# A change to a kernel

A Trainium2 kernel in raw Bass. Each change is traced through the code before it is run; then its result is given, and at the end why.

## The inputs

From the reference program:

~~~python
D_MODEL = 1024
BATCH = 1
SEQ = 512
DEPTH = 2
D_MIX = D_MODEL
MLA_HEADS = 4
MLA_NOPE = 128
MLA_ROPE = 64
MLA_V = 128
MLA_Q_RANK = 256
MLA_KV_RANK = 128
MLA_WIDTH = MLA_HEADS * MLA_V
ROPE_BASE = 10000.0
Q_BLOCK = 128
RWKV_WIDTH = D_MIX - MLA_WIDTH
RWKV_HEAD = 64
RWKV_HEADS = RWKV_WIDTH // RWKV_HEAD
DECAY_LORA = 64
AAA_LORA = 64
GATE_LORA = 128
GN_EPS = 64e-5
D_FF = 2816
CONV_W = 3
EPS = 1e-6
MLA_SIZES = (MLA_Q_RANK, MLA_KV_RANK, MLA_ROPE)
RWKV_SIZES = (RWKV_WIDTH, RWKV_WIDTH, RWKV_WIDTH, DECAY_LORA, DECAY_LORA, AAA_LORA, AAA_LORA, GATE_LORA)
MLA_IN = MLA_Q_RANK + MLA_KV_RANK + MLA_ROPE
RWKV_IN = 3 * RWKV_WIDTH + 2 * DECAY_LORA + 2 * AAA_LORA + GATE_LORA
D_IN = MLA_IN + RWKV_IN
kernel_name = 'hybrid_mla_rwkv7_convffn_adaln_encoder'
~~~

The reference program's inputs, by name, type and shape:

~~~text
x: float32 [1, 512, 1024]
c: float32 [1, 1024]
positions: int32 [1, 512]
ada_w: float32 [2, 1024, 6144]
ada_b: float32 [2, 6144]
w_in: float32 [2, 1024, 2368]
mla_q_norm: float32 [2, 256]
mla_w_uq: float32 [2, 256, 768]
mla_kv_norm: float32 [2, 128]
mla_w_ukv: float32 [2, 128, 1024]
mla_out_norm: float32 [2, 512]
rwkv_mu: float32 [2, 2, 1920]
rwkv_w0: float32 [2, 2, 512]
rwkv_w2: float32 [2, 2, 64, 512]
rwkv_a0: float32 [2, 2, 512]
rwkv_a2: float32 [2, 2, 64, 512]
rwkv_g2: float32 [2, 128, 512]
rwkv_k_k: float32 [2, 512]
rwkv_k_a: float32 [2, 512]
rwkv_r_k: float32 [2, 8, 64]
rwkv_gn_g: float32 [2, 512]
rwkv_gn_b: float32 [2, 512]
w_out: float32 [2, 1024, 1024]
ffn_w_up: float32 [2, 1024, 5632]
ffn_conv_w: float32 [2, 3, 2816]
ffn_conv_b: float32 [2, 2816]
ffn_w_down: float32 [2, 2816, 1024]
final_norm: float32 [1024]
~~~

## The kernel

This version passes the check below. Parts that the changes do not touch are left out, as marked.

~~~python
import numpy as np
import concourse.bass as bass
from concourse import mybir
from contextlib import ExitStack
F32 = mybir.dt.float32
F32R = mybir.dt.float32r
I32 = mybir.dt.int32
ALU = mybir.AluOpType
ACT = mybir.ActivationFunctionType
AX = mybir.AxisListType
P = 128
DM, SEQ, DEPTH = 1024, 512, 2
# ... lines 13 to 17 left out
RB = RW // P
C = 64
NCH = SEQ // C
NM = 4 * NCH
# ... lines 22 to 26 left out
NPROJ = 19
NTILE = NPROJ + KD
# ... lines 29 to 45 left out
class Steps:
    def __init__(self, sem, names):
        self.sem, self.names, self.turn = sem, names, 0
        self.index = {n: i for i, n in enumerate(names)}
        assert len(self.index) == len(names)
    def one(self, name):
        assert self.names[self.turn % len(self.names)] == name, (name, self.names[self.turn % len(self.names)])
        self.turn += 1
        return 1
    def at(self, name, rnd):
        return (rnd + 1) * len(self.names) + (self.index[name] + 1)
    def before(self, name, rnd):
        return rnd * len(self.names) + (self.index[name] + 1)
def trunk(nc, x, c, pos, cst, prm, tiles, mlp, ada, mlaw, lora, out):
    ctx = ExitStack()
    with ctx:
# ... lines 62 to 67 left out
        def steps(name, names):
            return Steps(ctx.enter_context(nc.semaphore(name)), names)
# ... lines 70 to 94 left out
        WORK, WORK_R = two_names("work", 24224)
# ... lines 96 to 104 left out
        at = lambda t, b: t[:, bass.ds(b * SEQ, SEQ)]
# ... lines 106 to 142 left out
        RAW = view(WORK, 4096, 4, SEQ)
# ... lines 144 to 162 left out
        XT = [view(WORK, 10240 + 1024 * p, 2, NCH, C) for p in range(2)]
        XD = view(WORK, 12288, NM, 32)
# ... lines 165 to 167 left out
        LT = WORK[:, 17440:17568]
        XC = WORK[:, 17568:17696]
        XR = WORK[:, 17696:17952]
# ... lines 171 to 207 left out
        spl_a = steps("spl_a", [f"t{k}" for k in range(3)])
        spl_q = steps("spl_q", [f"t{k}" for k in range(3)])
# ... lines 210 to 212 left out
        msp_q = steps("msp_q", ["l0"])
# ... lines 214 to 217 left out
        in_a = steps("in_a", ["raw0", "raw1", "raw2", "raw3", "xw", "xa", "txw", "xg", "txg"])
        in_v = steps("in_v", ["xw1", "xw2", "xa1", "xa2", "xg1", "xg2", "sxg"])
        rkv_a = steps("rkv_a", ["r", "k", "v"])
        rkv_v = steps("rkv_v", ["r1", "r2", "k1", "k2", "v1", "v2"])
        sta_p = steps("sta_p", [f"s{i}" for i in range(7)] + ["perm"])
        sta_a = steps("sta_a", [f"sq{i}" for i in range(7)] + [f"{w}{i}" for w in ("ln", "rs") for i in range(6)])
        sta_v = steps("sta_v", [f"kk{b}" for b in range(4)] + ["kp1", "kp2", "kp3", "kpm0", "kpm1", "qn0", "qn1", "kvn"]
                      + [f"kkn{b}" for b in range(4)])
        att_a = ["qA", "qB", "qp"]
        att_v = ["kA", "kB", "v0", "v1", "rp1", "rp2", "rp3"]
        att_p = ["qA", "qB", "qp", "kA", "kB", "v0", "v1", "perm"]
        for i in range(10):
            if i < 8:
                att_p.append(f"sc{i}")
                att_v += [f"mx{i}", f"nm{i}"]
                att_a.append(f"ex{i}")
            if 1 <= i < 9:
                att_v += [f"rc{i - 1}", f"pn{i - 1}"]
            if i >= 2:
                att_p.append(f"tr{i - 2}")
                att_a.append(f"pt{i - 2}")
            if i in (6, 9):
                att_p.append(f"pv{i // 9}")
            if i in (7, 9):
                att_v.append(f"o{i // 9}")
        att_a, att_v, att_p = steps("att_a", att_a), steps("att_v", att_v), steps("att_p", att_p)
        on_a = steps("on_a", [f"sq{i}" for i in range(4)] + ["ln", "rs"])
        on_p = steps("on_p", [f"s{i}" for i in range(4)])
        on_v = steps("on_v", [f"y{i}" for i in range(4)])
        D2, H2 = range(2), range(2)
        ear_p = steps("ear_p", ["W0", "W1", "A0", "A1"])
        ear_a = steps("ear_a", ["W0", "W1", "l0", "l1", "A0", "A1"])
        pre_a = steps("pre_a", ["Pp0", "Pi0", "Pp1", "Pi1", "f0", "f1"])
        vr_a = steps("vr_a", ["vr"])
        pre_v = steps("pre_v", ["cw0", "cw1"] + [f"{n}{d}" for d in D2 for n in ("z", "zf", "r", "em", "bb", "b")]
                      + [f"{n}{d}" for d in D2 for n in ("kd", "k")])
# ... lines 254 to 263 stand in the diff
        sc_a = steps("sc_a", ["T0", "R0", "SA0", "T1"] + [n for s in range(1, NCH) for n in [f"R{s}"] + ([f"T{s + 1}"] if s < NCH - 1 else []) + [f"SA{s}"]])
        sc_v = steps("sc_v", ["G0", "G1"] + [n for s in range(NCH - 1) for n in [f"S{s}"] + ([f"G{s + 2}"] if s < NCH - 2 else [])])
        tl_p, tl_a = steps("tl_p", ["cen", "GV", "gate"]), steps("tl_a", ["y", "sq", "cp", "ln", "rs"])
        tl_v = steps("tl_v", ["g1", "g2", "gt"])
        lane_v = sem("lane_v")
        up_p = steps("up_p", ["g0", "v0", "g1", "v1"])
        up_a = steps("up_a", ["cv0", "th0", "cv1", "th1"])
        up_v = steps("up_v", [f"{n}{q}" for q in range(2) for n in ("c1", "c2", "s", "a")])
        dnw_p = steps("dnw_p", ["w"])
        down_p = steps("down_p", [f"m{m}" for m in range(KD)])
        passed = {"sp": sem("sp_passed"), "pe": sem("pe_passed"), "dve": sem("dve_passed"), "pool": sem("pool_passed")}
        def settle(eng, name):
            eng.sem_inc(passed[name], 1)
        def credit(eng, mine):
            for s in mine:
                eng.sem_inc(s.sem, len(s.names))
        block = ctx.enter_context(nc.Block())
        @block.sync
        def _(sp):
            sp.dma_start(CACT, c.partition_broadcast(P)).then_inc(c_in, 16)
            for j in range(4):
                sp.dma_start(ADA0[j], ada[j]).then_inc(ada0_in[0], 16)
            sp.dma_start(CST[:, :], cst).then_inc(const_in, 16)
            sp.dma_start(X[:, :].rearrange("p (k t) -> p k t", k=KD), x).then_inc(x_in, 16)
            for j in range(4, 16):
                sp.dma_start(ADA0[j], ada[j]).then_inc(ada0_in[j // 4], 16)
            sp.dma_start(PR[:, :], prm[0]).then_inc(prm_in, 16)
            for s in range(3):
                sp.dma_start(ring[s], tiles[s]).then_inc(ring_in[s], 16)
            sp.dma_start(POS_IN.bitcast(I32), pos.partition_broadcast(P)).then_inc(pos_in, 16)
            def load_tile(l, t):
                sp.wait_ge(tile_done.sem, l * NTILE + t + (3 + 1))
                sp.dma_start(ring[t % 3], tiles[l * NTILE + t + 3]).then_inc(ring_in[t % 3], 16)
            def load_ada(n):
# ... lines 298 to 307 left out
            for l in range(DEPTH):
                if l:
                    sp.wait_ge(up_v.sem, up_v.before("a1", l * (NF // 2)))
# ... lines 311 to 323 left out
                for b in range(RB):
                    for i in range(3):
                        sp.wait_ge(tile_done.sem, l * NTILE + b * 3 + (7 + i + 4))
                        sp.dma_start(ring[(7 + i) % 3], tiles[l * NTILE + b * 3 + (7 + i + 3)]).then_inc(
# ... lines 328 to 332 left out
                for hp in range(HEADS // 2):
                    sp.wait_ge(att_p.sem, att_p.before("v1", l * 2 + hp))
# ... lines 335 to 343 left out
                sp.wait_ge(up_v.sem, up_v.before("a1", l * (NF // 2)))
                sp.dma_start(l_rw, lora[l]).then_inc(lora_in, 16)
                sp.wait_ge(tl_v.sem, tl_v.at("gt", l * RB + RB - 1))
                for t in range(NPROJ, NPROJ + 2):
# ... lines 348 to 350 left out
                for t in range(NPROJ + 2, NTILE - 3):
# ... lines 352 to 354 left out
                for t in range(NTILE - 3, NTILE):
# ... lines 356 to 389 left out
            for s in range(3):
                sp.wait_ge(ring_in[s], 16 * (DEPTH * NTILE // 3 + 1))
# ... lines 392 to 398 left out
        def _(pe):
            credit(pe, [tile_done, nrm_p, sta_p, att_p, on_p, ear_p, bon_p, tri_p, lev_p, sc_p, tl_p, up_p, dnw_p, down_p])
# ... lines 401 to 406 left out
            def own(s, ins, name):
                ins.then_inc(s.sem, s.one(name))
# ... lines 409 to 437 left out
            def rwkv_level(it, b, scan, early):
# ... lines 439 to 442 left out
                for d in D2:
                    for m in range(16 * d, 16 * d + 16):
                        last = pe.transpose(PS[1 + d][0:32, (m % 16) * 32:(m % 16) * 32 + 32], XD[0:32, m, :], ident[0:32, 0:32])
# ... lines 446 to 448 left out
                pe.wait_ge(lev_a.sem, lev_a.at("X1", it))
# ... lines 450 to 458 left out
                pe.wait_ge(lev_a.sem, lev_a.at("T1", it))
                for d in D2:
                    for c in range(NCH):
                        for e in range(2):
                            m = mi(d, e, c)
                            ins = mm(PS[1 + e][64 * e:64 * e + 32, (d * NCH + c) * 32:(d * NCH + c) * 32 + 32], X0T[32:64, m, :],
                                     XD[32:64, m, :], start=True, stop=True)
# ... lines 466 to 471 left out
            def scan_gram(it, s):
# ... lines 473 to 475 left out
                else:
                    pe.wait_ge(sc_v.sem, sc_v.before(f"G{NCH - 1}", it))
# ... lines 478 to 483 left out
            def scan_tokens(it, b, s):
                p = it % 2
                if s:
                    pe.wait_ge(sc_a.sem, sc_a.at(f"T{s - 1}", it))
                else:
                    pe.wait_ge(sc_a.sem, sc_a.before(f"T{NCH - 1}", it))
                    pe.wait_ge(vr_a.sem, vr_a.at("vr", it))
                for d in D2:
                    pe.transpose(PS[7][:, d * P:(d + 1) * P], BK[p][d][:, s, :, :].rearrange("p a t -> p (a t)"), ident)
                o = (V0 + b) * SEQ + C * (s - 1)
                pe.transpose(PS[7][:, 2 * P:3 * P], MIX[:, o:o + P], ident)
                own(sc_p, pe.transpose(PS[7][:, 3 * P:4 * P], VBR[p][:, C * s:C * s + P], ident), f"K{s}")
            def scan_values(it, s):
                pe.wait_ge(sc_v.sem, sc_v.at(f"G{s}", it))
                pe.wait_ge(sc_a.sem, sc_a.at(f"T{s}", it))
                for d, e in pairs:
                    last = mm(corner(PS[0], d, e), GR[s % 3][:, e, d, 0:C], TV[s % 2][:, 1, d, e * C:(e + 1) * C],
                              start=(d == 0), stop=(s == 0), skip_group_check=True)
                own(sc_p, last, f"L{s}")
            def natural(s, d):
                c = s if d == 0 else NCH - 1 - s
                return slice(c * C, (c + 1) * C)
            def scan_state(it, s):
                cur = SM[s % 2]
                pe.wait_ge(sc_v.sem, sc_v.at(f"S{s - 1}", it))
                for d, e in pairs:
                    rows = slice(64 * e, 64 * e + 64)
                    last = mm(corner(PS[0], d, e), ZR[it % 2][d][rows, s, 0, :], cur[rows, d, :], start=False, stop=True, skip_group_check=True)
                own(sc_p, last, f"R{s}")
                for d, e in pairs:
                    rows = slice(64 * e, 64 * e + 64)
                    mm(PS[2][rows, natural(s, d)], cur[rows, d, :], ZR[it % 2][d][rows, s, 1, :], start=False, stop=False, skip_group_check=True)
                if s < NCH - 1:
                    mm(PS[1][:, 2 * P:3 * P], ident, cur.rearrange("p d v -> p (d v)"), start=True, stop=False, skip_group_check=True)
# ... lines 518 to 524 stand in the diff
                    last = mm(corner(PS[1], d, e), XT[it % 2][rows, d, s, :], RHS[rows, d, :], start=(s in (0, NCH - 1) and d == 0), stop=True,
                              skip_group_check=True)
                own(sc_p, last, f"SA{s}")
            def scan_update(it, s):
                pe.wait_ge(sc_a.sem, sc_a.at(f"SA{s}", it))
                t = TV[s % 2]
                if s < NCH - 1:
                    for d, e in pairs:
                        last = mm(corner(PS[1][:, 2 * P:3 * P], d, e), t[:, 0, d, e * C:(e + 1) * C], t[:, 1, d, e * C:(e + 1) * C],
                                  start=False, stop=True, skip_group_check=True)
                    own(sc_p, last, f"S{s}")
                if s == 0:
                    pe.wait_ge(tl_a.sem, tl_a.before("y", it))
                for d, e in pairs:
                    last = mm(PS[2][64 * e:64 * e + 64, natural(s, d)], t[:, 1, d, e * C:(e + 1) * C], GR[s % 3][:, e, d, C:2 * C],
                              start=(s == 0 and d == 0), stop=(s == NCH - 1), skip_group_check=True)
                return last
            def tail_centre(it):
                pe.wait_ge(tl_a.sem, tl_a.at("y", it))
                pe.wait_ge(tl_v.sem, tl_v.before("gt", it))
                own(tl_p, mm(PS[5][:, :], centre, YS, start=True, stop=True), "cen")
            def tail_variance(it):
                pe.wait_ge(tl_a.sem, tl_a.at("sq", it))
                own(tl_p, mm(PS[6][:, :], head_ones, YQ, start=True, stop=True), "GV")
            def tail_gate(it, b):
                pe.wait_ge(tl_a.sem, tl_a.at("ln", it))
                own(tl_p, mm(PS[6][:, :], l_rw[:, b, 2, :], mix(XG), start=True, stop=True), "gate")
            def rwkv_round(l, cur, nxt):
                it, new, old = l * RB + cur, l * RB + nxt, l * RB + cur - 1
                scan, build, trail, early = cur >= 0, nxt < RB, cur > 0, nxt + 1 < RB
                for s in range(NCH):
                    if scan:
                        if s:
                            scan_state(it, s)
# ... lines 559 to 593 left out
                if build:
# ... lines 595 to 597 left out
                    pe.wait_ge(inv_v.sem, inv_v.at("x161", new))
# ... lines 599 to 611 left out
            def project(l, t, bank, part):
                pe.wait_ge(spl_q.sem, l * NTILE + t + (1 + 3))
# ... lines 614 to 616 left out
            def out_start(l, m, first, last):
                if first == 0:
                    pe.wait_ge(spl_q.sem, l * NTILE + NPROJ + m + (1 + 3))
                pe.wait_ge(y_v.sem, y_v.at(f"y{last - 1}", l))
                products(NPROJ + m, OUT_BANK[m], yhk, ylk, first, last)
            for l in range(DEPTH):
                norm_sums(2 * l)
                pe.wait_ge(spl_q.sem, l * NTILE + 2 + 3)
# ... lines 625 to 632 left out
                for b in range(RB):
                    for i in range(3):
                        t, bank = 7 + i, 4 + i
                        pe.wait_ge(spl_q.sem, l * NTILE + b * 3 + (t + 1 + 3))
                        pe.wait_ge(in_v.sem, in_v.at(("xw2", "xa2", "xg2")[i], l))
                        pe.wait_ge(rkv_v.sem, rkv_v.before(("r2", "k2", "v2")[i], l * RB + b))
# ... lines 639 to 648 left out
                for hp in range(HEADS // 2):
# ... lines 650 to 655 left out
                    pe.wait_ge(att_v.sem, att_v.before("o1", it))
                    pe.wait_ge(att_a.sem, att_a.before("pt7", it))
# ... lines 658 to 722 left out
                for m in range(2, KD):
                    pe.wait_ge(spl_q.sem, l * NTILE + NPROJ + m + (1 + 3))
                    if m >= 4:
                        pe.wait_ge(x_ready.sem, x_ready.at(f"x{m - 4}", 2 * l + 1))
                    products(NPROJ + m, OUT_BANK[m % 4], yhk, ylk, 0, KD)
# ... lines 728 to 730 left out
                def up_tile(i, q):
                    pe.wait_ge(up_v.sem, up_v.before(f"a{q}", l * (NF // 2) + i))
                    for half, part in enumerate((msp_q, msp_v)):
# ... lines 734 to 738 left out
                pe.wait_ge(up_v.sem, up_v.before("a0", l * (NF // 2)))
                pe.wait_ge(msp_q.sem, msp_q.at("l0", l * NMLP))
# ... lines 741 to 751 left out
                def down_tile(w, q, first, final):
                    for j, part in enumerate((msp_q, msp_v)):
# ... lines 754 to 773 left out
        def _(act):
            credit(act, [pro_a, nrm_a, in_a, rkv_a, sta_a, att_a, on_a, ear_a, pre_a, vr_a, tri_a, inv_a, lev_a, sc_a, tl_a, up_a, spl_a, y_a, msp_a, act_a])
# ... lines 776 to 786 left out
            def split_tile(l, t):
                act.wait_ge(ring_in[t % 3], (l * (NTILE // 3) + (t // 3 + 1)) * 16)
                F(ring_h[t % 3], ring[t % 3], ACT.Identity).then_inc(spl_a.sem, spl_a.one(f"t{t % 3}"))
            def split_half(q, half):
                F(MW_H[q][:, half], MW_IN[q][:, half], ACT.Identity).then_inc(msp_a.sem, msp_a.one(f"h{half}"))
# ... lines 792 to 800 left out
            def norm(n, h=True, first=0, last_but_one=lambda: None, second_half=lambda: None, before_rows=lambda: None):
# ... lines 802 to 815 left out
                for k in range(KD):
                    act.wait_ge(nrm_v.sem, nrm_v.at(f"t{k}", n))
                    F(hhk(k), hk(k), ACT.Identity, bias=MOD[:, h + k:h + k + 1]).then_inc(nrm_a.sem, nrm_a.one(f"h{k}"))
            def own(s, ins, name):
                ins.then_inc(s.sem, s.one(name))
            def early_decay(it, b):
                act.wait_ge(bon_p.sem, bon_p.before("BON", it))
# ... lines 823 to 825 left out
            def early_shift(it):
                for d in D2:
                    act.wait_ge(ear_a.sem, ear_a.at(f"W{d}", it))
                    own(ear_a, F(LW[d], LW[d], ACT.Identity, bias=ones[:, 0:1]), f"l{d}")
            def early_rate(it, b):
                for d in D2:
                    act.wait_ge(ear_p.sem, ear_p.at(f"A{d}", it))
                    own(ear_a, F(AA[d], facing(PS[5 + d][:, :], d), ACT.Tanh, bias=col(DR, b + DRV["a0h"] + 4 * d), scale=0.5), f"A{d}")
            def grown(it, d):
                act.wait_ge(pre_v.sem, pre_v.at(f"cw{d}", it))
                own(pre_a, F(PP[d], CW[d], ACT.Exp, scale=DECAY / 2), f"Pp{d}")
            def shrunk(it, d):
                act.wait_ge(pre_v.sem, pre_v.at(f"cw{d}", it))
                own(pre_a, F(PI[d], CW[d], ACT.Exp, scale=-DECAY / 2), f"Pi{d}")
            def factor(it, b, d):
                act.wait_ge(ear_a.sem, ear_a.at("A1", it))
                own(pre_a, F(LW[d], AA[d], ACT.Identity, bias=col(DR, b + DRV["ka_c"]), scale=col(DR, b + DRV["ka_h"])), f"f{d}")
            def backward_values(it, b):
                act.wait_ge(sc_p.sem, sc_p.before(f"K{NCH - 1}", max(it - 1, 0)))
                own(vr_a, F(VBR[it % 2][:, C:C + SEQ], mix(V0 + b)[:, ::-1], ACT.Identity), "vr")
            def triangle(it, d):
                act.wait_ge(tri_p.sem, tri_p.at(f"B{d}", it))
                for e in range(2):
                    m = mi(d, e, 0)
                    own(tri_a, F(LB[0:64, m:m + NCH, :], PS[5 + e][0:64, :].rearrange("p (c t) -> p c t", c=NCH), ACT.Identity),
                        f"B{d}{e}")
            sixteen_of = lambda parts, o: XL[parts, o:o + 512].rearrange("p (c r) -> p c r", r=32)[:, :, 0:16]
            lower, upper = slice(0, 64), slice(64, 128)
            def inverse_rows(it):
                act.wait_ge(inv_v.sem, inv_v.at("in", it))
                own(inv_a, F(LL[upper, 512:1024].rearrange("p (a j) -> p a j", j=32)[:, :, 0:16],
                             LL[lower, 512:1024].rearrange("p (a j) -> p a j", j=32)[:, :, 0:16], ACT.Identity), "low")
            def inverse_second(it):
                act.wait_ge(inv_v.sem, inv_v.at("x8", it))
# ... lines 860 to 875 stand in the diff
                scan_state(it, 0)
                if early:
                    triangle(it + 1, 0)
                for e in range(2):
                    act.wait_ge(lev_p.sem, lev_p.at(f"Z{e}", it))
                    rows = slice(64 * e, 64 * e + 32)
                    own(lev_a, F(XT[it % 2][rows, :, :, 32:64], PS[1 + e][rows, :].rearrange("p (d c t) -> p d c t", d=2, c=NCH), ACT.Identity), f"Z{e}")
            def scan_ring(it, s):
                act.wait_ge(sc_p.sem, sc_p.at(f"K{s}", it))
                own(sc_a, F(TV[s % 2].rearrange("p u d x -> p (u d x)"), PS[7][:, :], ACT.Identity), f"T{s}")
            def scan_state(it, s):
                act.wait_ge(sc_p.sem, sc_p.at(f"R{s}" if s else "L0", it))
                own(sc_a, F(RHS.rearrange("p d v -> p (d v)"), PS[0][:, 0:P], ACT.Identity), f"R{s}")
            def scan_solve(it, s):
                act.wait_ge(sc_p.sem, sc_p.at(f"SA{s}", it))
                for e in range(2):
                    rows = slice(64 * e, 64 * e + 64)
                    last = F(TV[s % 2][0:64, 1, :, e * C:(e + 1) * C], PS[1][rows, 0:P].rearrange("p (d v) -> p d v", d=2), ACT.Identity)
                own(sc_a, last, f"SA{s}")
            def tail_take(it):
                act.wait_ge(sc_p.sem, sc_p.at("Y", it))
                act.wait_ge(tl_p.sem, tl_p.before("cen", it))
                own(tl_a, F(YS, PS[2][:, :], ACT.Identity), "y")
            def tail_square(it):
                logs_next()
                act.wait_ge(tl_p.sem, tl_p.at("cen", it))
                own(tl_a, F(YQ, PS[5][:, :], ACT.Square), "sq")
                own(tl_a, F(mix(R0 + it % RB), PS[5][:, :], ACT.Identity), "cp")
            def y_head(l, k):
                F(yhk(k), yk(k), ACT.Identity).then_inc(y_a.sem, y_a.one(f"y{k}"))
            def tail_log(it):
                act.wait_ge(tl_p.sem, tl_p.at("GV", it))
                own(tl_a, F(YQ, PS[6][:, :], ACT.Ln, bias=k_gneps, scale=1.0 / 64), "ln")
# ... lines 909 to 961 left out
            def scaled(bank, dst, j):
                return F(dst, PS[bank][:, :], ACT.Identity, scale=col(DR, DRV["mu_c"] + j))
            for l in range(DEPTH):
# ... lines 965 to 973 left out
                for j in range(4):
                    split_tile(l, j + 2)
                    act.wait_ge(tile_done.sem, l * NTILE + (j + 1 + 3))
                    F(RAW[:, j, :], PS[j][:, :], ACT.Identity).then_inc(in_a.sem, in_a.one(f"raw{j}"))
                if l == 0:
                    trig()
                for j, name in enumerate(("xw", "xa", "xg")):
                    split_tile(l, j + 6)
                    act.wait_ge(tile_done.sem, l * NTILE + (4 + j + 1 + 3))
# ... lines 983 to 989 left out
                for b in range(RB):
                    for i, name in enumerate("rkv"):
                        s = (9 + i) % 3
                        act.wait_ge(ring_in[s], (l * (NTILE // 3) + b + ((9 + i) // 3 + 1)) * 16)
                        F(ring_h[s], ring[s], ACT.Identity).then_inc(spl_a.sem, spl_a.one(f"t{s}"))
                        act.wait_ge(tile_done.sem, l * NTILE + b * 3 + (7 + i + 1 + 3))
                        scaled(4 + i, MIX[:, bass.ds(b * SEQ + 4 * i * SEQ, SEQ)], b * 3 + (3 + i)).then_inc(rkv_a.sem, rkv_a.one(name))
                logs_next()
                for i in range(7):
                    if i >= 2:
                        act.wait_ge(sta_p.sem, sta_p.at(f"s{i - 2}", l))
                    if i < 3:
                        if i == 0:
                            act.wait_ge(in_a.sem, in_a.at("txg", l))
                        src = RAW[:, i, :]
                    else:
                        act.wait_ge(sta_v.sem, sta_v.at(f"kk{i - 3}", l))
                        src = mix(KK0 + i - 3)
                    F(sq[i % 2], src, ACT.Square).then_inc(sta_a.sem, sta_a.one(f"sq{i}"))
# ... lines 1009 to 1015 left out
                for hp in range(HEADS // 2):
                    it = l * 2 + hp
                    act.wait_ge(sta_v.sem, sta_v.at("kkn3", l))
                    act.wait_ge(att_p.sem, att_p.before("pv1", it))
                    for j, (name, dst) in enumerate((("qA", QN[:, 0, :]), ("qB", QN[:, 1, :]), ("qp", QPR))):
                        act.wait_ge(att_p.sem, att_p.at(name, it))
                        F(dst, PS[j][:, :], ACT.Identity, scale=SCALE).then_inc(att_a.sem, att_a.one(name))
                    for i in range(10):
# ... lines 1024 to 1029 left out
                        if i >= 2:
# ... lines 1031 to 1033 left out
                            F(PTb[e][:, :, qb * P:(qb + 1) * P], PS[2 + j % 2][:, :].rearrange("p (a b) -> p a b", a=4),
                              ACT.Identity).then_inc(att_a.sem, att_a.one(f"pt{j}"))
# ... lines 1036 to 1066 left out
                for t in range(NPROJ + 2, NTILE):
                    if t >= NPROJ + 4:
                        square(2 * l + 1, t - NPROJ - 4)
                    split_tile(l, t)
                def first_half():
                    act.wait_ge(tile_done.sem, (l + 1) * NTILE + 3)
# ... lines 1073 to 1075 left out
                with act.Fori(0, NF // 2) as i:
                    it = l * (NF // 2) + i
                    for q in range(2):
# ... lines 1079 to 1083 left out
                        act.wait_ge(up_v.sem, up_v.before(f"s{q}", it))
                        F(CV[q], PS[2 * q][:, :], ACT.Identity, bias=col(PR, i * 2 + (PRM["conv_b"] + q)),
                          scale=col(PR, i * 2 + (PRM["conv_w"] + NF + q))).then_inc(up_a.sem, up_a.one(f"cv{q}"))
                        act.wait_ge(up_v.sem, up_v.at(f"c2{q}", it))
                        act.wait_ge(up_v.sem, up_v.before(f"a{q}", it))
                        F(TH[q], CV[q], ACT.Tanh, scale=0.5).then_inc(up_a.sem, up_a.one(f"th{q}"))
                def split_acts(w, q):
                    for j in range(2):
                        F(ACT_H[q][:, j, :], MIX[:, bass.ds(w * (2 * SEQ) + j * SEQ, SEQ)], ACT.Identity).then_inc(
# ... lines 1093 to 1108 left out
        def _(dve):
            credit(dve, [x_ready, ada_done, pro_v, nrm_v, lay_v, in_v, rkv_v, sta_v, att_v, on_v, pre_v, bon_v, inv_v, sc_v, tl_v, up_v, y_v, msp_v, act_v])
# ... lines 1111 to 1168 left out
            def lanes_ready():
                dve.memset(XL[:, :], 0.0).then_inc(lane_v, 1)
                dve.wait_ge(lane_v, 1)
                dve.tensor_copy(XL[:, :].rearrange("p (a x) -> p a x", x=33)[:, :, 0], ones[:, 0:32]).then_inc(lane_v, 1)
                for p in range(2):
                    dve.memset(VBR[p][:, 0:C], 0.0).then_inc(lane_v, 1)
            def own(s, ins, name):
                ins.then_inc(s.sem, s.one(name))
# ... lines 1177 to 1237 left out
            def inverse_16_first(it):
                dve.wait_ge(inv_v.sem, inv_v.at("x7", it))
                own(inv_v, products(cube(0, 8, 8, 8), square(LL, 256, 8, 8), square(XL, 0, 8, 8), 8, 8, 8), "m8")
                dve.wait_ge(inv_v.sem, inv_v.at("m8", it))
                own(inv_v, dve.tensor_reduce(LT[:, 0:64], LTMP[:, 0:512].rearrange("p (x j) -> p x j", j=8), AX.X, ALU.add), "t8")
            def inverse_16_second(it):
                own(inv_v, dve.tensor_copy(XC[:, 0:64].rearrange("p (a j) -> p a j", a=8), square(XL, 264, 8, 8).rearrange("p j a -> p a j")), "r8")
                dve.wait_ge(inv_v.sem, inv_v.at("r8", it))
                own(inv_v, products(cube(512, 8, 8, 8), XC[:, 0:64].rearrange("p (x j) -> p x j", j=8),
                                    LT[:, 0:64].rearrange("p (x j) -> p x j", j=8), 8, 8, 8), "n8")
            def inverse_16_end(it):
                dve.wait_ge(inv_v.sem, inv_v.at("n8", it))
                own(inv_v, dve.tensor_reduce(square(XL, 8, 8, 8), cube(512, 8, 8, 8), AX.X, ALU.add), "x8")
                dve.wait_ge(inv_v.sem, inv_v.at("x8", it))
                for name, half, o in (("xa", upper, 256), ("xb", lower, 0)):
                    own(inv_v, dve.tensor_copy(XC[half].rearrange("p (c j) -> p c j", c=8), square(XL, o, 8, 16, lower)), name)
            t16, x16 = LT.rearrange("p (c a) -> p c a", c=8), XR.rearrange("p (a j) -> p a j", a=16)
            def inverse_32_first(it):
                dve.wait_ge(inv_a.sem, inv_a.at("low", it))
                dve.wait_ge(inv_v.sem, inv_v.at("xb", it))
                own(inv_v, products(cube(0, 8, 16, 16), square(LL, 512, 16, 16), XC.rearrange("p (c j) -> p c j", c=8), 16, 8, 16), "m16")
            def inverse_32_mid(it):
                dve.wait_ge(inv_v.sem, inv_v.at("m16", it))
                own(inv_v, dve.tensor_reduce(t16, cube(0, 8, 16, 16), AX.X, ALU.add), "t16")
            def inverse_32_second(it):
                dve.wait_ge(inv_a.sem, inv_a.at("rb", it))
                dve.wait_ge(inv_v.sem, inv_v.at("t16", it))
                for h in range(2):
                    nj = 8 + 8 * h
                    own(inv_v, products(cube(512 * h, 8, 8, nj), x16[:, 8 * h:8 * h + 8, 0:nj], t16[:, :, 0:nj], 8, 8, nj), f"n16{h}")
            def inverse_32_end(it):
                for h in range(2):
                    dve.wait_ge(inv_v.sem, inv_v.at(f"n16{h}", it))
                    own(inv_v, dve.tensor_reduce(square(XL, 16 + 8 * h, 8, 8), cube(512 * h, 8, 8, 8 + 8 * h), AX.X, ALU.add), f"x16{h}")
                dve.wait_ge(inv_v.sem, inv_v.at("x161", it))
# ... lines 1273 to 1286 stand in the diff
                    f"G{s}")
            def scan_state(it, s):
                dve.wait_ge(sc_p.sem, sc_p.at(f"S{s}", it))
                own(sc_v, TTT(SM[(s + 1) % 2], PS[1][:, 2 * P:3 * P].rearrange("p (d v) -> p d v", d=2),
                              EM[it % 2][:, :, s].unsqueeze(2).to_broadcast([P, 2, C]), ALU.mult), f"S{s}")
            def tail_norm(it, b):
                dve.wait_ge(tl_p.sem, tl_p.at("gate", it))
                dve.wait_ge(tl_a.sem, tl_a.at("rs", it))
                own(tl_v, STT(YQ, mix(R0 + b), col(PR, b + PRM["gn_g"]), YQ, ALU.mult, ALU.mult), "g1")
                dve.wait_ge(tl_v.sem, tl_v.at("g1", it))
                own(tl_v, STT(YQ, YQ, col(PR, b + PRM["gn_b"]), yk(4 + b), ALU.add, ALU.add), "g2")
                dve.wait_ge(tl_v.sem, tl_v.at("g2", it))
                own(tl_v, TTT(yk(4 + b), YQ, PS[6][:, :], ALU.mult), "gt")
            def y_rest(l, k):
                dve.wait_ge(y_a.sem, y_a.at(f"y{k}", l))
                TTT(ylk(k), yk(k), plain(yhk(k)), ALU.subtract).then_inc(y_v.sem, y_v.one(f"y{k}"))
            def rwkv_round(l, cur, nxt):
                it, new, old = l * RB + cur, l * RB + nxt, l * RB + cur - 1
                scan, build, trail, early = cur >= 0, nxt < RB, cur > 0, nxt + 1 < RB
                for s in range(NCH):
                    if scan and s < NCH - 1:
                        scan_state(it, s)
                    if scan and s < NCH - 2:
                        scan_ring(it, s + 2)
                    if build:
                        if s == 0:
                            if scan:
                                keys(new, nxt, 0)
                            inverse_in(new)
                            inverse_half(new)
                            if scan:
                                keys(new, nxt, 1)
                        if s == 1:
                            if scan:
                                bonus(new, nxt)
                            inverse_8(new, 1, 5)
                        if s == 2:
                            inverse_8(new, 5, 8)
                            inverse_16_first(new)
                        if s == 3:
                            inverse_16_second(new)
                            inverse_16_end(new)
                        if s == 4:
                            bonus_end(new, nxt)
                            inverse_32_first(new)
                        if s == 5:
                            inverse_32_mid(new)
                        if s == 6:
                            inverse_32_second(new)
                        if s == 7:
                            if trail:
                                tail_norm(old, cur - 1)
                            if early:
                                for d in D2:
                                    decay_sum(new + 1, d)
                            inverse_32_end(new)
                            inverse_out(new)
                    if trail and not build:
                        if s in (1, 3):
                            y_rest(l, s - 1)
                            y_rest(l, s)
                        if s == 6:
                            y_rest(l, 4)
                            y_rest(l, 5)
                            tail_norm(old, cur - 1)
                            y_rest(l, KD - 2)
                if build:
                    scan_ring(new, 0)
                    if early:
                        if scan:
# ... lines 1357 to 1364 stand in the diff
                    scan_ring(new, 1)
            def norm_rows(n, sc, sh):
                def rest(k):
                    dve.wait_ge(nrm_a.sem, nrm_a.at(f"h{k}", n))
                    STT(hlk(k), hk(k), MOD[:, sh + k:sh + k + 1], plain(hhk(k)), ALU.add, ALU.subtract).then_inc(
                        nrm_v.sem, nrm_v.one(f"l{k}"))
                dve.wait_ge(nrm_a.sem, nrm_a.at("rstd", n))
                for k in range(KD):
                    STT(hk(k), xk(k), MOD[:, sc + k:sc + k + 1], rs[1], ALU.mult, ALU.mult).then_inc(nrm_v.sem, nrm_v.one(f"t{k}"))
                    if k:
                        rest(k - 1)
                rest(KD - 1)
            def rest_mlp(l, u, q):
                dve.wait_ge(msp_a.sem, msp_a.at("h1", l * NMLP + u))
                TTT(MW_L[q][:, 1], MW_IN[q][:, 1], plain(MW_H[q][:, 1]), ALU.subtract).then_inc(msp_v.sem, msp_v.one("l1"))
            def shift(bank, dst, j, s, a, b, rnd):
                STT(dst[:, 1:SEQ], PS[bank][:, 0:SEQ - 1], col(PR, j + PRM["mu0"]), dst[:, 1:SEQ], ALU.mult, ALU.add).then_inc(s.sem, s.one(a))
                dve.wait_ge(s.sem, s.at(a, rnd))
                return STT(dst[:, 0:SEQ - 1], PS[bank][:, 1:SEQ], col(PR, j + PRM["mu1"]), dst[:, 0:SEQ - 1], ALU.mult, ALU.add)
            for l in range(DEPTH):
                dve.wait_ge(prm_in, (l + 1) * 16)
                dve.wait_ge(mod_kept, 8 if l == 0 else l * 24 + 22)
                def lay(ins, name):
                    ins.then_inc(lay_v.sem, lay_v.one(name))
                    dve.wait_ge(lay_v.sem, lay_v.at(name, l))
                pcol = lambda n, w: PR[:, PRM[n]:PRM[n] + w]
                dcol = lambda n, w: DR[:, DRV[n]:DRV[n] + w]
                lay(TTT(MOD[:, 0:16], MODR[:, 0:16], PR[:, 0:16], ALU.add), "modA")
                lay(TSC(MOD[:, 8:16], MOD[:, 8:16], 1.0, None, ALU.add), "modA1")
                lay(TSC(dcol("w0h", 16), pcol("w0", 16), 0.5, None, ALU.mult), "w0h")
                lay(TSC(dcol("ka_h", 4), pcol("k_a", 4), 0.5, None, ALU.mult), "kah")
                lay(TSC(dcol("ka_c", 4), pcol("k_a", 4), -0.5, 1.0, ALU.mult, ALU.add), "kac")
                lay(TSC(dcol("r_kh", 4), pcol("r_k", 4), 0.5, None, ALU.mult), "rkh")
                lay(TTT(dcol("mu_c", 15), pcol("mu0", 15), pcol("mu1", 15), ALU.add), "mu01")
# ... lines 1399 to 1403 left out
                for j, name in enumerate(("xw", "xa", "xg")):
# ... lines 1405 to 1408 left out
                    elif j < 2:
# ... lines 1410 to 1487 left out
                for p in range(2):
                    for e in range(2):
                        dve.memset(XT[p][64 * e + 32:64 * e + 64, :, :, 0:32], 0.0).then_inc(lane_v, 1)
# ... lines 1491 to 1507 left out
                for m in range(KD):
                    dve.wait_ge(tile_done.sem, l * NTILE + (NPROJ + m + 1 + 3))
# ... lines 1510 to 1530 left out
                                ALU.mult).then_inc(up_v.sem, up_v.one(f"a{q}"))
                if l + 1 < DEPTH:
                    up_tiles(0, 2, 40)
                    dve.wait_ge(mod_kept, 24)
                else:
                    dve.wait_ge(mod_kept, 48)
                lay(TTT(MOD[:, 40:48], MODR[:, 40:48], PR[:, 40:48], ALU.add), "modC")
                if l + 1 < DEPTH:
                    up_tiles(2, NF // 2 - 2, 0)
                else:
                    up_tiles(0, NF // 2, None)
                def rest_acts(w, q):
                    for j in range(2):
                        block, rest = (t[:, bass.ds(w * (2 * SEQ) + j * SEQ, SEQ)] for t in (MIX, MIX_R))
                        dve.wait_ge(act_a.sem, act_a.at(f"h{j}", l * NDN + w))
                        TTT(rest, block, plain(ACT_H[q][:, j, :]), ALU.subtract).then_inc(act_v.sem, act_v.one(f"l{j}"))
                rest_acts(0, 0)
                rest_acts(1, 1)
                rest_mlp(l, NUP + 1, 1)
                with dve.Fori(1, NDN // 2) as i:
                    for q in range(2):
                        rest_acts(i * 2 + q, q)
                        rest_mlp(l, i * 2 + (NUP + q), q)
                        if l + 1 < DEPTH and q == 0:
                            ada_cols(i * 2 + 34, i + 41)
                rest_acts(NDN - 1, 0)
                rest_mlp(l, NMLP - 1, 0)
                for m in range(KD):
                    dve.wait_ge(down_p.sem, down_p.at(f"m{m}", l))
                    STT(xk(m), PS[DN_BANK[m]][:, :], MOD[:, 40 + m:41 + m], xk(m), ALU.mult, ALU.add).then_inc(
                        x_ready.sem, x_ready.one(f"x{m}"))
            dve.wait_ge(nrm_a.sem, nrm_a.at("rstd", 2 * DEPTH))
            for k in range(KD):
                STT(xk(k), xk(k), CST[:, K_GAIN + k:K_GAIN + k + 1], rs[1], ALU.mult, ALU.mult).then_inc(
# ... lines 1565 to 1571 stand in the diff
                pool.tensor_tensor(ring_l[s], ring[s], plain(ring_h[s]), ALU.subtract).then_inc(spl_q.sem, spl_q.one(f"t{s}"))
            def rest_mlp(n, q):
# ... lines 1574 to 1585 stand in the diff
                with pool.Fori(0, NMLP // 2) as i:
                    for q in range(2):
                        rest_mlp(l * NMLP + i * 2 + (1 + q), 1 - q)
def _blocks(w, starts, width=P):
    rows = w.shape[0]
    return np.stack([w[:, s:s + width].reshape(rows // P, P, width).transpose(1, 0, 2) for s in starts])
def _columns(v):
    return np.ascontiguousarray(v.reshape(-1, P).T)
def _constants():
    cst = np.zeros((P, NCST), np.float32)
    i = np.arange(P)
    cst[:, K_ID:K_ID + P] = np.eye(P)
    cst[:, K_ONE:K_ONE + P] = 1
    cst[:, K_BD:K_BD + P] = i[:, None] // 64 == i[None, :] // 64
    cst[i, K_SWAP + (i ^ 32)] = 1
    cst[:, K_CEN:K_CEN + P] = np.eye(P) - (i[:, None] // C == i[None] // C) / C
    for d in range(2):
        t = i[None] % C if d == 0 else C - 1 - i[None] % C
        cst[:, K_GM + P * d:K_GM + P * d + P] = np.where(i[None] < C, (i[:, None] >= C) & (i[:, None] % C < i[None]), i[:, None] % C <= t)
    cst[:, K_SCAN:K_SCAN + SEQ] = np.arange(SEQ) % C != 0
    half = ROPE // 2
    cst[:, K_FREQ] = (np.float32(10000.0) ** (-np.arange(half, dtype=np.float32) / np.float32(half)))[i % half]
    for e in range(2):
        cst[:, K_HEAD + e] = i // 64 == e
    cst[:, K_SIGN] = np.where(i % 64 < 32, -1, 1)
    cst[:, K_EPS], cst[:, K_GNEPS], cst[:, K_KKEPS] = EPS, GN_EPS, KK_EPS
    return cst
def kernel(**inputs):
    import concourse.bacc as bacc
    from concourse.bass_utils import run_bass_kernel_spmd
    a = {k: np.asarray(v) for k, v in inputs.items()}
    cst = _constants()
    cst[:, K_GAIN:K_GAIN + KD] = _columns(a["final_norm"])
    arrays = {"x_dram": np.ascontiguousarray(a["x"][0].T.reshape(KD, P, SEQ).transpose(1, 0, 2)),
# ... lines 1620 to 1668 left out
~~~

## The check

Each version is built for the chip and then run in the instruction-level simulator with its race detector on. The run must end, and the outputs must be finite and agree with the reference within bounds. A version can fail by a data race, a semaphore race, a deadlock, NaN or inf, wrong values, a read of memory that it has not written, or a refusal by the build. The simulator fills memory that was never written with NaN and refuses most reads of bytes that still belong to an earlier tile. The race detector takes semaphore waits and drains, with what follows from them, as order. Queue order serves between TensorE's matmuls and transposes, except in the row-tile case below; on another engine it does not order a compute instruction's write after an earlier compute instruction's read, whatever the distance. It also counts as data races, when nothing orders them, two engines on one PSUM bank and 32-partition quadrant, reads included; two matmuls from different row tiles of one tiling mode into one bank and quadrant; and two Pool instructions in which different Q7 cores both read or both write the same 16 partitions, the cores being counted from each operand's start partition. A wait on an engine's compute instruction covers its earlier compute instructions. Most reads of SBUF or PSUM bytes last written under another tensor's name are refused, padding included.

## Change 1, to the kernel above

~~~diff
--- before.py
+++ after.py
@@ -254,10 +254,11 @@
         bon_v, bon_p = steps("bon_v", ["kbs", "kbr", "bon"]), steps("bon_p", ["BON"])
         tri_p, tri_a = steps("tri_p", ["B0", "B1"]), steps("tri_a", [f"B{d}{e}" for d in D2 for e in D2])
         inv_v = steps("inv_v", ["in", "half", "x1"] + [f"{n}{i}" for i in range(2, 8) for n in "mx"]
-                      + ["m8", "t8", "r8", "n8", "x8", "xa", "xb", "m16", "t16", "n160", "n161", "x160", "x161", "join", "out", "d0", "d1"])
+                      + ["m8", "t8", "r8", "n8", "x8", "xa", "xb", "m16", "t16", "n160", "n161", "x160", "x161", "join", "out"])
         inv_a = steps("inv_a", ["low", "x22", "ra", "rb"])
         lev_p = steps("lev_p", ["X0", "X1", "T0", "T1", "Z0", "Z1"])
-        lev_a = steps("lev_a", ["X0", "X1", "D0", "D1", "T0", "T1", "Z0", "Z1"])
+        lev_a = steps("lev_a", ["X0", "X1", "T0", "T1", "Z0", "Z1"])
+        dia_q = steps("dia_q", [f"d{e}{q}" for q in range(2) for e in range(2)])
         sc_p = steps("sc_p", ["G0", "K0", "G1", "L0", "K1"] + [n for s in range(NCH) for n in ([f"R{s}"] if s else []) + [f"SA{s}"]
                      + ([f"G{s + 2}"] if s < NCH - 2 else []) + (["S0", "L1"] if s == 0 else [f"L{s + 1}", f"S{s}"] if s < NCH - 1 else [])
                      + ([f"K{s + 2}"] if s < NCH - 2 else [])] + ["Y"])
@@ -518,7 +519,7 @@
             def scan_solve(it, s):
                 pe.wait_ge(sc_a.sem, sc_a.at(f"R{s}", it))
                 if s == 0:
-                    pe.wait_ge(inv_v.sem, inv_v.at("d1", it))
+                    pe.wait_ge(dia_q.sem, dia_q.at("d11", it))
                     pe.wait_ge(lev_a.sem, lev_a.at("Z1", it))
                 for d, e in pairs:
                     rows = slice(64 * e, 64 * e + 64)
@@ -860,16 +861,11 @@
                 own(inv_a, F(sixteen_of(lower, 528), sixteen_of(upper, 0), ACT.Identity), "x22")
                 for name, half in (("ra", upper), ("rb", lower)):
                     own(inv_a, F(XR[half].rearrange("p (a j) -> p j a", a=16), sixteen_of(upper, 0), ACT.Identity), name)
-            def diagonal(it, q):
-                src = XD[32 * q:32 * q + 32].rearrange("p (d e c) t -> p e d c t", d=2, e=2)[:, 1]
-                own(lev_a, F(XT[it % 2][64 + 32 * q:96 + 32 * q, :, :, 32 * q:32 * q + 32], src, ACT.Identity), f"D{q}")
             def level(it, early):
                 sixteen = lambda ap: ap.rearrange("p (a b) -> p a b", a=16)
                 for d in D2:
                     act.wait_ge(lev_p.sem, lev_p.at(f"X{d}", it))
                     own(lev_a, F(X0T[0:32, 16 * d:16 * d + 16, :], sixteen(PS[1 + d][0:32, :]), ACT.Identity), f"X{d}")
-                for q in range(2):
-                    diagonal(it, q)
                 for d in D2:
                     act.wait_ge(lev_p.sem, lev_p.at(f"T{d}", it))
                     own(lev_a, F(X0T[32:64, 16 * d:16 * d + 16, :], sixteen(PS[1 + d][64 * d + 32:64 * d + 64, :]), ACT.Identity), f"T{d}")
@@ -1273,14 +1269,11 @@
                 own(inv_v, dve.tensor_copy(square(XL, 272, 8, 16, lower), square(XL, 16, 8, 16, upper)), "join")
             def inverse_out(it):
                 dve.wait_ge(lev_p.sem, lev_p.before("Z1", it))
-                dve.wait_ge(lev_a.sem, lev_a.before("D1", it))
+                dve.wait_ge(dia_q.sem, dia_q.before("d11", it))
+                dve.wait_ge(lev_a.sem, lev_a.before("Z1", it))
                 dve.wait_ge(inv_v.sem, inv_v.at("join", it))
                 settle(dve, "dve")
                 own(inv_v, dve.transpose(XD[0:64].rearrange("p m t -> p t m"), XL[0:64, 0:1024].rearrange("p (c i) -> p i c", c=32)), "out")
-            def diagonal(it, q):
-                dve.wait_ge(inv_v.sem, inv_v.at("out", it))
-                src = XD[32 * q:32 * q + 32].rearrange("p (d e c) t -> p e d c t", d=2, e=2)[:, 0]
-                own(inv_v, dve.tensor_copy(XT[it % 2][32 * q:32 * q + 32, :, :, 32 * q:32 * q + 32], src), f"d{q}")
             def scan_ring(it, s):
                 dve.wait_ge(sc_p.sem, sc_p.at(f"G{s}", it))
                 own(sc_v, TTT(GR[s % 3].rearrange("p e d x -> p e (d x)"), PAIR[:, :, 0:256], gmask.unsqueeze(1).to_broadcast([P, 2, 256]), ALU.mult),
@@ -1357,8 +1350,6 @@
                             dve.wait_ge(sc_p.sem, sc_p.at("Y", it))
                         queries(new + 1, nxt + 1, 0)
                         removals(new + 1, nxt + 1, 0)
-                    for q in range(2):
-                        diagonal(new, q)
                     if early:
                         queries(new + 1, nxt + 1, 1)
                         removals(new + 1, nxt + 1, 1)
@@ -1565,7 +1556,7 @@
                     x_ready.sem, x_ready.one(f"x{k}"))
         @block.gpsimd
         def _(pool):
-            credit(pool, [spl_q, msp_q])
+            credit(pool, [spl_q, msp_q, dia_q])
             def rest_tile(t, n):
                 s = t % 3
                 pool.wait_ge(spl_a.sem, n + (1 + 3))
@@ -1574,12 +1565,30 @@
                 pool.wait_ge(msp_a.sem, msp_a.at("h0", n))
                 pool.tensor_tensor(MW_L[q][:, 0], MW_IN[q][:, 0], plain(MW_H[q][:, 0]), ALU.subtract).then_inc(
                     msp_q.sem, msp_q.one("l0"))
+            def diagonals(it):
+                pool.wait_ge(inv_v.sem, inv_v.at("out", it))
+                last = None
+                for q in range(2):
+                    parts = XD[32 * q:32 * q + 32].rearrange("p (d e c) t -> p e d c t", d=2, e=2)
+                    for e in range(2):
+                        if last:
+                            pool.wait_ge(dia_q.sem, dia_q.at(last, it))
+                        elif it % RB:
+                            pool.wait_ge(dia_q.sem, dia_q.before("d11", it))
+                        else:
+                            pool.wait_ge(spl_q.sem, (it // RB) * NTILE + NPROJ + 1 + (1 + 3))
+                        last = f"d{e}{q}"
+                        pool.tensor_copy(XT[it % 2][64 * e + 32 * q:64 * e + 32 * q + 32, :, :, 32 * q:32 * q + 32], parts[:, e]).then_inc(
+                            dia_q.sem, dia_q.one(f"d{e}{q}"))
             for l in range(DEPTH):
                 with pool.Fori(0, (NPROJ + 2) // 3) as i:
                     for t in range(3):
                         rest_tile(t, l * NTILE + i * 3 + t)
                 pool.wait_ge(att_p.sem, att_p.at("pv1", l * 2 + 1))
                 settle(pool, "pool")
+                for it in range(l * RB, l * RB + RB):
+                    diagonals(it)
+                pool.wait_ge(dia_q.sem, dia_q.at("d11", l * RB + RB - 1))
                 for t in range(NPROJ + 2, NTILE):
                     rest_tile(t, l * NTILE + t)
                 rest_mlp(l * NMLP, 0)
~~~

### Trace

1. The diff, hunk by hunk.
- Hunk 1: `inv_v` loses "d0", "d1"; `lev_a` loses "D0", "D1"; a new counter `dia_q` has names d00, d10, d01, d11.
- Hunk 2: PE `scan_solve` at s == 0 waits on `dia_q` "d11" instead of `inv_v` "d1".
- Hunk 3: ScalarE `diagonal` (the e = 1 copies from `XD` into `XT`) is removed.
- Hunk 4: VectorE `inverse_out` waits on `dia_q.before("d11")` and `lev_a.before("Z1")` instead of `lev_a.before("D1")`; VectorE `diagonal` (e = 0) is removed.
- Hunk 5: the VectorE calls to `diagonal` are removed.
- Hunk 6: Pool credits `dia_q`.
- Hunk 7: Pool `diagonals(it)` makes four copies `XD` to `XT[it % 2]` per round, placed after `settle(pool, "pool")`, with a final wait on "d11".

2. Counter values. With 4 names, `at(name, rnd)` = 4(rnd+1) + index + 1 and `before("d11", it)` = 4·it + 4. The credit gives 4. For it = 0 the copies raise the count to 5, 6, 7, 8; `at("d00",0)` = 5 and `at("d11",0)` = 8. For it = 1 the wait `before("d11",1)` = 8, met by d11 of round 0. The loop order (q outer, e inner) gives d00, d10, d01, d11, which matches the name list. RB is 4, from the four "kk" names and 512/128. The last round is it = 7, `at("d11",7)` = 36. Each increment follows a wait on the previous one, so every value has one source.

3. Shapes. `XD` is 32 × 32 per partition; "(d e c)" with d = 2, e = 2 gives c = 8, and `parts[:, e]` is [32, 2, 8, 32]. The destination `XT[..][32 partitions, :, :, 32 columns]` is [32, 2, 8, 32]. Both operands lie in SBUF, which GpSimd may access. For e = 1 the source starts at partition 0 or 32 and the destination at 64 or 96. The Trainium skill does not say whether a Pool copy may have operands starting on different partitions. The check counts cores "from each operand's start partition", which presumes such operands exist; a refusal remains an open point.

4. Pool against Pool. Copy d00 reads `XD[0:32]`, d10 reads `XD[0:32]` at other offsets, d01 and d11 read `XD[32:64]`, so partitions 32–47 fall to core 0 counted from the start. The Trainium skill, GPSIMD Engine Reference, warns that consecutive Pool instructions do not order the Q7 cores. Does each copy wait on its neighbour? Inside a round, `pool.wait_ge(dia_q.sem, dia_q.at(last, it))` does it. Between rounds, `dia_q.before("d11", it)` does it. The later `rest_tile` calls follow `dia_q.at("d11", l * RB + RB - 1)`.

5. The first copy of a layer waits on `spl_q` at l·NTILE + NPROJ + 1 + 4. KD = 1024/128 = 8, so NTILE = 27 and for l = 0 the value is 24. The loop `Fori(0, 7)` runs 21 tiles; credit 3 plus 21 is 24, the last `rest_tile`. For l = 1: 27 + 24 = 51, and 3 + 27 + 21 = 51. The value is reached by Pool's own earlier work, and it covers the preceding `rest_mlp` calls as earlier instructions of the engine.

6. Reading `XD`. The writer is the `dve.transpose` "out", and `diagonals` starts with `inv_v.at("out", it)`. The next overwrite in round it+1 waits on `dia_q.before("d11", it+1)` = `at("d11", it)`, which covers all four Pool reads. PE reads of `XD` stay covered by `lev_p.before("Z1", it)`. The name is `WORK` on both sides.

7. Writing `XT[it % 2]` after its earlier reads. PE last read this buffer in `scan_solve(it-2, 7)`. Is the Pool write ordered after it? Pool waits on "out"(it), issued in the round with cur = it−1. Before it VectorE passes `lev_p.before("Z1", it)` and, at s = 0 of that round, `sc_p.at("S0", it-1)`. `sc_p` counts S0(it−1) after SA7(it−2), and a wait on an engine's compute instruction covers its earlier compute instructions. For it = l·RB and l·RB+1 the previous users are a layer back, or the attention views, and Pool has passed `att_p.at("pv1", l * 2 + 1)`. The chain closes through `dve.wait_ge(sc_p.sem, sc_p.at(f"S{s}", it))`.

8. Overlap with other writers of `XT`. ScalarE "Z" writes rows 64e..64e+32, columns 32:64. The memsets write rows 64e+32..64e+64, columns 0:32. Pool writes rows 64e+32q..+32, columns 32q..+32: q = 0 gives upper rows with columns 0:32, q = 1 lower rows with columns 32:64. The three sets are disjoint and together fill the 64 × 64 block per e. The removed copies wrote rows 32q (e = 0) and 64+32q (e = 1) from `[:, 0]` and `[:, 1]`; the new ones write the same blocks from the same sources.

9. Reading `XT`. PE `scan_solve` waits on `dia_q.at("d11", it)` and `lev_a.at("Z1", it)`. The removed wait on `inv_v` "d1" also covered all earlier VectorE work, the memsets of `XT` among them. The new chain is d11 ← "out"(it), and a wait on "out" covers VectorE's earlier instructions. Apart from the copy "d0", which is now Pool's, only `queries(new+1, .., 0)`, `removals` and `scan_ring(new, 0)` stood between "out" and "d1"; `scan_solve` reads `XT` and `RHS` and writes PS[1], none of which those calls are shown to touch. G0 is waited for in `scan_values`.

10. Removed VectorE wait `inv_v.at("out", it)` in `diagonal`. It ordered later VectorE work after the transpose's read of `XL`. The next VectorE writes to `XL` come in the following round, after `sc_p.at("S0", it)`. S0(it) follows SA0(it), which follows d11(it), which follows "out"(it). When that round builds, `scan` holds and `scan_state(it, 0)` comes first at s = 0. ScalarE's "x22" write to `XL` waits on `inv_v.at("x8")` of the next round, later still. Other hand-written waits on these counters may sit in lines left out; `Steps` recomputes the printed ones.

11. Deadlock. Does Pool, held in `diagonals`, owe anything earlier? Tiles up to NPROJ+1 are split before it, and PE `out_start` for m = 0, 1 needs at most 24. Tiles from NPROJ+2 are needed only after the rounds, at `range(2, KD)`. `diagonals(it)` needs "out"(it), which needs d11(it−1) and ScalarE Z1(it−1), both from the previous round. The new wait `lev_a.before("Z1", it)` refers to `level(it-1)`, in the previous round, whose PE inputs depend on "out"(it−1). Pool reaches the rounds after "pv1", which precedes the scan's use of `WORK`. No cycle forms in the printed lines.

12. Weighing. The counters agree, the four blocks equal the removed ones, and every new access is ordered by a printed wait. The riskiest new access is the Pool write into `XT[it % 2]` after PE's reads two rounds earlier, closed by `pool.wait_ge(inv_v.sem, inv_v.at("out", it))` together with VectorE's wait on `sc_p` "S0". The remaining possibilities, none certain, are a refusal of the partition-shifted Pool copy and a cross-core Pool conflict with unprinted work. The version is expected to pass.

Verdict before the run: it passes the check (chance of passing: 77 in 100).

### Result

The version passed the check. It also gave the right result on a Trainium2 chip.

## Why change 1 passed

A near version failed with a data race:

~~~text
RaceCondition: Serialization hazard (Pool instruction with Q7 core 4 writing SBUF partitions 64-79 then Pool instruction with Q7 core 0 writing SBUF partitions 64-79): the earlier instruction is Pool instruction #32 and engine Pool is only synchronized with Pool instructions through #30 when the current instruction issues; two Q7 cores both reading, or both writing, the same 16 SBUF partitions at the same time can corrupt data and hang the Pool engine (seen on trn2 hardware). Make the Pool engine wait for the earlier instruction's completion before it issues the current one.
Earlier instruction:
[cut]
~~~

From that version to this one:

~~~diff
--- before.py
+++ after.py
@@ -1568,8 +1568,15 @@
             def diagonals(it):
                 pool.wait_ge(inv_v.sem, inv_v.at("out", it))
-                pool.wait_ge(lane_v, 2 * (it // RB + 1) * 2 + 2)
+                last = None
                 for q in range(2):
                     parts = XD[32 * q:32 * q + 32].rearrange("p (d e c) t -> p e d c t", d=2, e=2)
                     for e in range(2):
+                        if last:
+                            pool.wait_ge(dia_q.sem, dia_q.at(last, it))
+                        elif it % RB:
+                            pool.wait_ge(dia_q.sem, dia_q.before("d11", it))
+                        else:
+                            pool.wait_ge(spl_q.sem, (it // RB) * NTILE + NPROJ + 1 + (1 + 3))
+                        last = f"d{e}{q}"
                         pool.tensor_copy(XT[it % 2][64 * e + 32 * q:64 * e + 32 * q + 32, :, :, 32 * q:32 * q + 32], parts[:, e]).then_inc(
                             dia_q.sem, dia_q.one(f"d{e}{q}"))
@@ -1582,4 +1589,5 @@
                 for it in range(l * RB, l * RB + RB):
                     diagonals(it)
+                pool.wait_ge(dia_q.sem, dia_q.at("d11", l * RB + RB - 1))
                 for t in range(NPROJ + 2, NTILE):
                     rest_tile(t, l * NTILE + t)
~~~

The fragile place is Pool against Pool. The four `pool.tensor_copy` calls in `diagonals` write `XT` from start partitions 64e+32q = 0, 64, 32, 96, while their sources start at 0, 0, 32, 32. The deciding rule comes from the check and the message: Q7 cores are counted from each operand's start partition, and two Pool instructions may not have different cores both reading, or both writing, the same 16 partitions without a wait. The Trainium skill, GPSIMD Engine Reference, agrees that consecutive Pool instructions do not order the cores.

In the near version's message, core 4 on partitions 64–79 implies an operand starting at partition 0 that spans at least 80 partitions, likely the last 128-partition `rest_tile` subtraction. Core 0 on 64–79 implies a destination starting at 64, which is copy d10. Inside `diagonals` that version waited only on `inv_v` "out" and `lane_v`, both raised by VectorE. On trn2 this has been seen to corrupt data and hang the engine, as the message says; that kernel was not run on a chip.

Here the layer's first copy waits on `spl_q` at 0·27+19+1+4 = 24, credit 3 plus 21 tiles, and at 51 for l = 1. Each later copy waits on its predecessor through `dia_q`, so d10 follows that tile. The closing wait on `dia_q.at("d11", l * RB + RB - 1)` likely guards the reverse pair, copies before the next `rest_tile`; a version lacking only that line was not run.

The trace in hindsight. Steps 4 and 5 decided it: they named the cross-core Pool hazard and closed it with the `dia_q` chain and the `spl_q` wait, 24 and 51 on recount. Step 12 ranked the write after PE's reads as riskiest; the near version's run points at the Pool waits of steps 4 and 5 instead. Steps 2 and 5 inferred RB = 4 and KD = 8, whose definitions rest on left-out lines. Steps 7, 9, 10 and 11 leaned on the unprinted PE round order, `queries` and `removals`. The build and the chip run settle step 3's doubt: the Pool copy between different start partitions is accepted and gave the right result.

To carry over. When copies whose operands start on different partitions move onto GpSimd, count the Q7 cores from each operand's start partition against the Pool instruction before, between and after them, full-width ones included. Each such neighbour in which different cores both read, or both write, the same 16 partitions needs a wait that follows its completion, most simply on Pool's own semaphore, or an explicit drain on Pool; a wait on another engine's counter supplies this order only where that count itself follows the Pool instruction's completion.
